# A change to a kernel

A Trainium2 kernel in raw Bass. Each change is traced through the code before it is run; then its result is given, and at the end why.

## The inputs

From the reference program:

~~~python
D_MODEL = 1024
BATCH = 1
SEQ = 1024
DEPTH = 2
GRID_W = 64
CTX_LEN = 256
N_MIXERS = 3
HEAD_DIM = 64
ROT_FREQS = HEAD_DIM // 4
ROPE_THETA = 10000.0
Q_BLOCK = 128
DIFF_HEADS = D_MODEL // (2 * HEAD_DIM)
DIFF_V_DIM = 2 * HEAD_DIM
SWA_Q_HEADS = D_MODEL // HEAD_DIM
SWA_KV_HEADS = 4
SWA_GROUP = SWA_Q_HEADS // SWA_KV_HEADS
WINDOW = 128
FOURIER_GROUPS = 4
FOURIER_GROUP_DIM = D_MODEL // FOURIER_GROUPS
N_GROUPS = 4
EXPERTS_PER_GROUP = 8
N_EXPERTS = N_GROUPS * EXPERTS_PER_GROUP
TOP_K = 2
D_EXPERT = 512
MOE_BLOCK = 128
EPS = 1e-6
NEG_INF = -1e30
kernel_name = 'hybrid_diffusion_trunk_diffattn_swa_fnet_hmoe'
_drawn_inputs = setup_inputs
def setup_inputs(seed: int = 0) -> dict:
    key = jax.random.key(seed)
    ks = iter(jax.random.split(key, 40))
    def nrm(shape, scale):
        return scale * jax.random.normal(next(ks), shape, jnp.float32)
    d = D_MODEL
    n_a = len(range(0, DEPTH, N_MIXERS))
    n_b = len(range(1, DEPTH, N_MIXERS))
    n_f = len(range(2, DEPTH, N_MIXERS))
    return {
        'x': nrm((BATCH, SEQ, d), 1.0),
        'c': nrm((BATCH, d), 1.0),
        'ctx': nrm((BATCH, CTX_LEN, d), 1.0),
        'c_ctx': nrm((d,), 1.0),
        'ada_w': nrm((DEPTH, d, 6 * d), 0.5 * d ** -0.5),
        'ada_b': nrm((DEPTH, 6 * d), 0.02),
        'norm1_g': 1.0 + nrm((DEPTH, d), 0.05),
        'norm2_g': 1.0 + nrm((DEPTH, d), 0.05),
        'a_wqkv': nrm((n_a, d, 3 * DIFF_HEADS * 2 * HEAD_DIM), d ** -0.5),
        'a_wo': nrm((n_a, DIFF_HEADS * DIFF_V_DIM, d), (DIFF_HEADS * DIFF_V_DIM) ** -0.5),
        'a_q_norm': 1.0 + nrm((n_a, HEAD_DIM), 0.05),
        'a_k_norm': 1.0 + nrm((n_a, HEAD_DIM), 0.05),
        'a_lambda_q1': nrm((n_a, HEAD_DIM), 0.1),
        'a_lambda_k1': nrm((n_a, HEAD_DIM), 0.1),
        'a_lambda_q2': nrm((n_a, HEAD_DIM), 0.1),
        'a_lambda_k2': nrm((n_a, HEAD_DIM), 0.1),
        'a_subln_g': 1.0 + nrm((n_a, DIFF_V_DIM), 0.05),
        'b_wqkv': nrm((n_b, d, (SWA_Q_HEADS + 2 * SWA_KV_HEADS) * HEAD_DIM), d ** -0.5),
        'b_wo': nrm((n_b, SWA_Q_HEADS * HEAD_DIM, d), (SWA_Q_HEADS * HEAD_DIM) ** -0.5),
        'b_q_norm': 1.0 + nrm((n_b, HEAD_DIM), 0.05),
        'b_k_norm': 1.0 + nrm((n_b, HEAD_DIM), 0.05),
        'b_sink': nrm((n_b, SWA_Q_HEADS), 0.5),
        'f_wo': nrm((n_f, d, d), d ** -0.5),
        'r_w1': nrm((DEPTH, d, N_GROUPS), d ** -0.5),
        'r_b1': nrm((DEPTH, N_GROUPS), 0.01),
        'r_w2': nrm((DEPTH, N_GROUPS, d, EXPERTS_PER_GROUP), d ** -0.5),
        'r_b2': nrm((DEPTH, N_GROUPS, EXPERTS_PER_GROUP), 0.01),
        'e_w13': nrm((DEPTH, N_EXPERTS, d, 2 * D_EXPERT), d ** -0.5),
        'e_w2': nrm((DEPTH, N_EXPERTS, D_EXPERT, d), D_EXPERT ** -0.5),
    }
def setup_inputs(seed=0):
    import zlib
    import numpy as np
    out = dict(_drawn_inputs(seed))
    spreads = {}
    factors = {'norm1_g': 4.963,
     'a_q_norm': 8.0,
     'a_k_norm': 8.0,
     'a_lambda_q1': 4.972,
     'a_lambda_q2': 8.0,
     'a_lambda_k2': 4.891,
     'a_subln_g': 3.336,
     'b_q_norm': 8.0,
     'b_k_norm': 8.0,
     'b_sink': 8.0,
     'r_b1': 8.0,
     'r_b2': 8.0}
    for name, (base, spread) in spreads.items():
        noise = np.random.default_rng([zlib.crc32(name.encode()), seed]).standard_normal(out[name].shape)
        drawn = base * np.exp(spread * noise) if base else spread * noise
        out[name] = __import__('jax').numpy.asarray(drawn.astype(out[name].dtype))
    for name, factor in factors.items():
        out[name] = (out[name] * factor).astype(out[name].dtype)
    return out
~~~

## The kernel

This version passes the check below. Parts that the changes do not touch are left out, as marked.

~~~python
import math
import concourse.bass as bass
from concourse import mybir
F32 = mybir.dt.float32
BF16 = mybir.dt.bfloat16
F32R = mybir.dt.float32r
I32 = mybir.dt.int32
ALU = mybir.AluOpType
ACT = mybir.ActivationFunctionType
AX = mybir.AxisListType.X
P = 128
D = 1024
KD = D // P
SEQ, CTX = 1024, 256
TX, TC = SEQ // P, CTX // P
TA = TX + TC
NTOK = SEQ + CTX
HALF = 512
HD = 64
# ... lines 20 to 22 left out
NG, EPG = 4, 8
NE = NG * EPG
# ... lines 25 to 39 left out
def build(nc, x, c, ctx, c_ctx, ada_w, ada_b, norm1_g, norm2_g, a_wqkv, a_wo, a_q_norm, a_k_norm,
          a_lambda_q1, a_lambda_k1, a_lambda_q2, a_lambda_k2, a_subln_g, b_wqkv, b_wo, b_q_norm,
          b_k_norm, b_sink, r_w1, r_b1, r_w2, r_b2, e_w13, e_w2, consts, out):
    ds = bass.ds
    nc.disable_value_cache = True
    def dram(name, shape):
        return nc.dram_tensor(name, shape, F32, kind="Internal").ap()
    mod_d = dram("mod_d", [2, 2, 6 * D])
    qk_d = dram("qk_d", [16, 2, P, NTOK])
    xs_d = dram("xs_d", [NTOK, D])
    h2_d = dram("h2_d", [NTOK, D])
    y_d = dram("y_d", [2 * NTOK, D])
    def sb(name, shape, dt=F32):
        return nc.alloc_sbuf_tensor(name, shape, dt)
# ... lines 54 to 63 left out
    subg = sb("subg", [P, 1])
# ... lines 65 to 68 left out
    sinks = sb("sinks", [P, 16])
    negsink = sb("negsink", [P, 16])
    wrt = sb("wrt", [P, 2, KD, NG + NE])
    brt = sb("brt", [P, 2, NG + NE])
    normg = sb("normg", [P, 2, KD])
    mod_a = sb("mod_a", [P, 2, 2, KD])
    mod_b = sb("mod_b", [P, 2, 2, KD])
    logits = sb("logits", [P, TA, NG + NE])
# ... lines 77 to 82 stand in the diff
    arena0_at = (arena0 + 63) // 64 * 64
    limit = nc.sbuf_usable_end
    class Arena:
        def __init__(self, tag, at=None):
            self.tag, self.at = tag, at or arena0_at
        def __call__(self, name, shape, dt=F32):
            size = (4 if dt != BF16 else 2) * math.prod(shape[1:])
            t = nc.alloc_sbuf_tensor_at(f"{self.tag}_{name}", shape, dt, offset=self.at)
            self.at += (size + 63) // 64 * 64
            assert self.at <= limit, (self.tag, name, self.at, limit)
            return t
    psum = nc.alloc_psum_tensor("psum", [P, 8, HALF], F32)
    def sem(name):
        return nc.alloc_semaphore(name)
# ... lines 97 to 102 left out
    class Chain:
        def __init__(self, name):
            self.sem, self.base, self.n = sem(name), 0, 0
        def link(self, eng, ins):
            self.n += 1
            ins.then_inc(self.sem, 1)
            eng.wait_ge(self.sem, self.base + self.n)
        def trips(self, eng, n, body):
            if n == 1:
                return body(0)
            start, self.n = self.base + self.n, 0
            with eng.Fori(0, n) as i:
                per = self.per_trip
                self.base, self.n = start + i * per, 0
                body(i)
                assert self.n == per, (self.n, per)
            self.base, self.n = start + n * per, 0
    dvec, poolc = Chain("s_dve_chain"), Chain("s_pool_chain")
    def trips(eng, n, body, chain=None, links=0):
        if chain is None:
            if n == 1:
                return body(0)
            with eng.Fori(0, n) as i:
                body(i)
            return
        chain.per_trip = links
        chain.trips(eng, n, body)
    def tile_steps(eng, tiles, step, chain=None, links=0):
# ... lines 131 to 133 left out
    def settled(eng, s, value):
        eng.wait_ge(s, value)
        if not isinstance(value, int):
            eng.sem_inc(s_settled, 1)
    s_const, s_small = sem("s_const"), sem("s_small")
# ... lines 139 to 144 left out
    s_px = [sem("s_px0"), sem("s_px1")]
    s_pss, s_prs, s_py0 = sem("s_pss"), sem("s_prs"), sem("s_py0")
    s_pxn, s_ptp, s_pta, s_ptd = sem("s_pxn"), sem("s_ptp"), sem("s_pta"), sem("s_ptd")
    s_pu = sem("s_pu")
    s_pst = [sem("s_pst0"), sem("s_pst1")]
    s_pg = sem("s_pg")
    s_qw = [sem("s_qw0"), sem("s_qw1")]
# ... lines 152 to 154 left out
    s_qst = [sem("s_qst0"), sem("s_qst1")]
# ... lines 156 to 161 left out
    A = Arena("qkv", Q.at)
    qw = A("w", [P, 2, KD, HALF])
# ... lines 164 to 171 left out
    qstg = A("stg", [P, 2, 2, 4, P], F32R)
    after_qkv = A.at
    A = Arena("ada", after_qkv)
    PASS = 4 * HALF
    adaw = A("w", [P, 3, PASS])
    adab = A("b", [P, 6, HALF])
    crow = A("crow", [32, P])
# ... lines 179 to 208 stand in the diff
        if n >= 3:
            sp.wait_ge(s_adarow, n - 2)
        sp.dma_start(adaw[:, n % 3], ada_w[l, k * P:(k + 1) * P, p * PASS:(p + 1) * PASS]).then_inc(s_adaw[n % 3], 16)
# ... lines 212 to 229 stand in the diff
        if l == 0:
            sp.dma_start(crow[0:8, :], c.rearrange("o (k p) -> (o k) p", p=P)).then_inc(s_crow, 16)
# ... lines 232 to 234 left out
            load_x(sp, l, 0)
# ... lines 236 to 243 left out
            for t in range(2, TA):
                load_x(sp, l, t)
                if t == 3:
                    load_qkv(sp, l, 1)
            for chunk in (2, 3, 4):
                load_qkv(sp, l, chunk)
            for n in range(8, 11):
                load_ada(sp, n)
# ... lines 252 to 273 stand in the diff
        p, k = n // 8, n % 8
        if p >= 2 and k == 0:
            pe.wait_ge(s_adasum, 4 * (p - 1))
        pe.wait_ge(s_adaw[n % 3], 16 * (n // 3 + 1))
        for j in range(4):
            ins = nc.tensor.matmul(psum[32 * j:32 * j + 2, cond_bank(p), :], cs[:, :, k], adaw[:, n % 3, j * HALF:(j + 1) * HALF], start=(k == 0), stop=(k == KD - 1))
# ... lines 280 to 285 left out
    def pe_front(pe, l):
        units = UNIT[l]
        def turn(t):
            T = TA * l + t
            pe.wait_ge(s_pxn, T + 1)
            if t >= 2:
                pe.wait_ge(s_pta, T - 1)
                if l == 0:
                    pe.wait_ge(s_ptd, t - 1)
            for k in range(KD):
                ins = nc.tensor.transpose(psum[:, 4 + 2 * (t % 2) + k // 4, (k % 4) * P:(k % 4 + 1) * P], pxn[:, t % 2, k * P:(k + 1) * P], ident)
            ins.then_inc(s_ptp, 1)
        def product(u):
            if u.t == 0:
                pe.wait_ge(s_qw[u.C % 2], 16 * (u.C // 2 + 1))
            if u.chunk == 0:
# ... lines 302 to 309 stand in the diff
            ins.then_inc(s_qacc, 1)
            if u.n + 1 == len(units) or units[u.n + 1].chunk != u.chunk:
                pe.wait_ge(s_qacc, u.U + 1)
                pe.sem_inc(s_qwfree, 1)
        def turn_back(u):
            if not u.heads:
# ... lines 316 to 321 left out
        if l == 0:
            pe.sem_inc(s_qwfree, 2)
# ... lines 324 to 335 left out
        for u in units:
# ... lines 337 to 342 left out
            if u.kind == "v":
                for n in range(8 + 2 * (s - FIRST_V), 10 + 2 * (s - FIRST_V)):
                    pe_cond(pe, n)
# ... lines 346 to 366 stand in the diff
                (lamv[:, 0], a_lambda_q1), (lamv[:, 1], a_lambda_k1), (lamv[:, 2], a_lambda_q2),
                (lamv[:, 3], a_lambda_k2)]
        for dst, src in vecs:
            act.dma_start(dst, src.broadcast_to([P, HD])).then_inc(s_adabias, 16)
        act.wait_ge(s_adazero, 1)
        for l in range(2):
            for j in range(4):
                act.dma_start(adab[32 * j:32 * j + 2, 3 * l:3 * l + 3], ada_b[l:l + 1, :].rearrange("o (p j n) -> j o p n", p=3, j=4)[j].broadcast_to([2, 3, HALF])).then_inc(s_adabias, 16)
    def act_put_mod(act, p):
        act.wait_ge(s_adasum, 4 * (p + 1))
        for j in range(4):
            act.dma_start(mod_d[p // 3, :, p % 3 * PASS + j * HALF:p % 3 * PASS + (j + 1) * HALF], adab[32 * j:32 * j + 2, p]).then_inc(s_adaput, 16)
    def act_front(act, l):
        units = UNIT[l]
        def weigh(t):
            act.wait_ge(s_px[t % 2], px_count(l, t))
            if t >= 2:
                act.wait_ge(s_pxn, TA + t - 1)
                act.wait_ge(s_pst[t % 2], 16 * (t // 2))
            nc.scalar.activation(pu[:, t % 2], py2[:, t % 2, 0], ACT.Copy, scale=wsel[:, 0, t:t + 1]).then_inc(s_py0, 1)
        def square(t):
            if l == 0:
# ... lines 389 to 395 stand in the diff
            s = int(t >= TX)
            act.wait_ge(s_ptp, TA * l + t + 1)
            for k in range(KD if l else KD // 2):
                ins = nc.scalar.activation(hT[:, k, t * P:(t + 1) * P], psum[:, 4 + 2 * (t % 2) + k // 4, (k % 4) * P:(k % 4 + 1) * P], ACT.Identity,
                                           bias=mod_b[:, l, s, k:k + 1], scale=mod_a[:, l, s, k:k + 1])
            ins.then_inc(s_pta, 1)
        def evac(u):
            if not u.heads:
                return
            nb = u.heads // 2
            act.wait_ge(s_qtr, u.R + 3)
            act.wait_ge(s_qst[u.par], 32 * (u.R // 2) + 16)
# ... lines 408 to 414 stand in the diff
                at = (u.chunk - 4) * HALF
                nc.scalar.activation(V[:, u.t, at:at + HALF], psum[:, u.par, :], ACT.Copy).then_inc(s_qaccfree, 1)
            if u.kind == "kv":
                nc.scalar.activation(vstg[:, u.t, :], psum[:, u.par, 256:512], ACT.Copy)
            if u.heads:
                nc.scalar.activation(qsq[:, u.par, 0:u.heads * HD], psum[:, u.par, 0:u.heads * HD], ACT.Square, scale=1 / 8).then_inc(s_qsq, 1)
        if l == 0:
            act.sem_inc(s_qaccfree, 2)
            act.sem_inc(s_qst[0], 16)
            act.sem_inc(s_qst[1], 16)
# ... lines 425 to 438 left out
        for s in range(len(units) + 2):
# ... lines 440 to 445 left out
            if 1 <= s <= len(units):
                take(units[s - 1])
# ... lines 448 to 455 stand in the diff
                        act_put_mod(act, p)
                if v == 20:
# ... lines 458 to 461 left out
        else:
            for par in range(2):
                act.wait_ge(s_pst[par], 16 * (TA // 2))
        for par in range(2):
            act.wait_ge(s_qst[par], 16 + 32 * [40, 66][l] // 2)
    def pool_rstd(pool, dst, src, half, ready, request):
        settled(pool, *request)
        poolc.link(pool, nc.gpsimd.tensor_scalar(src, src, EPS, None, ALU.add))
        nc.gpsimd.tensor_tensor(dst, src, half, ALU.pow).then_inc(ready, 1)
    def pool_front(pool, l):
# ... lines 472 to 474 left out
        def rotate(u):
            if not u.heads:
                return
            heads, par = u.heads, u.par
            pool_rstd(pool, qrs[:, par, 0:heads], qms[:, par, 0:heads], neghalf[:, 0:heads], s_qrs, (s_qms, u.R + 1))
            pool.wait_ge(s_qxn, u.R + 1)
            src = qxn[:, par, 0:heads * HD].rearrange("p (h a b f) -> p h a b f", a=2, b=2, f=16)
# ... lines 482 to 498 left out
    def dve_cond(dve, p):
        dve.wait_ge(s_adarow, 8 * (p + 1))
        for j in range(4):
            rows = slice(32 * j, 32 * j + 2)
            nc.vector.tensor_tensor(adab[rows, p], psum[rows, cond_bank(p), :], adab[rows, p], ALU.add).then_inc(s_adasum, 1)
# ... lines 504 to 527 left out
    def dve_small(dve):
# ... lines 529 to 532 left out
        dve.wait_ge(s_small, n_small)
        nc.vector.tensor_scalar(negsink[:, :], sinks[:, :], -1.0, None, ALU.mult)
        dvec.link(dve, nc.vector.tensor_scalar(subg[:, :], subg[:, :], 1.0 - LAM_INIT, None, ALU.mult))
        dvec.link(dve, nc.vector.tensor_tensor(lamw[:, :, :], lamv[:, 0:4:2], lamv[:, 1:4:2], ALU.mult))
        nc.vector.reduce_sum(lams[:, 0:2], lamw[:, :, :], AX).then_inc(s_lam, 1)
    def dve_lambda(dve):
# ... lines 539 to 550 stand in the diff
            dve.wait_ge(s_px[t % 2], px_count(l, t))
            dve.wait_ge(s_py0, t + 1)
# ... lines 553 to 565 stand in the diff
            for k in range(KD // 2, KD):
                ins = nc.vector.tensor_scalar(hT[:, k, t * P:(t + 1) * P], psum[:, 4 + 2 * (t % 2) + k // 4, (k % 4) * P:(k % 4 + 1) * P],
                                              mod_a[:, l, s, k:k + 1], mod_b[:, l, s, k:k + 1], ALU.mult, ALU.add)
            ins.then_inc(s_ptd, 1)
        def mean(u):
            if u.heads:
                dve.wait_ge(s_qsq, u.R + 1)
                nc.vector.reduce_sum(qms[:, u.par, 0:u.heads], qsq[:, u.par, 0:u.heads * HD].rearrange("p (h d) -> p h d", d=HD), AX).then_inc(s_qms, 1)
        def low(u):
            if u.heads:
                m = u.heads // 2 * P
                dve.wait_ge(s_qhi, u.R + 1)
                nc.vector.tensor_tensor(qstg[:, u.par, 1].rearrange("p b n -> p (b n)")[:, 0:m], psum[:, 2 + u.par, 0:m],
                                        qstg[:, u.par, 0].bitcast(F32).rearrange("p b n -> p (b n)")[:, 0:m], ALU.subtract).then_inc(s_qev, 1)
        def rotate(u):
            if not u.heads:
                return
            n, par, heads = u.heads * HD, u.par, u.heads
            dve.wait_ge(s_qrs, u.R + 1)
            xn3 = qxn[:, par, 0:n].rearrange("p (h d) -> p h d", d=HD)
            nc.vector.tensor_tensor(xn3, psum[:, par, 0:n].rearrange("p (h d) -> p h d", d=HD),
                                    qrs[:, par, 0:heads].unsqueeze(2).broadcast_to([P, heads, HD]), ALU.mult).then_inc(s_qxn, 1)
            dve.wait_ge(s_qxn, u.R + 1)
            dve.sem_inc(s_qaccfree, 1)
# ... lines 590 to 595 left out
        if l == 0:
# ... lines 597 to 600 left out
            dve.sem_inc(s_qtr, 2)
            dve.sem_inc(s_qev, 2)
# ... lines 603 to 611 left out
        else:
            dve_rope(dve, l)
            dve.wait_ge(s_pg, 32)
# ... lines 615 to 644 left out
    s_kq, s_aq = [sem("s_kq0"), sem("s_kq1")], [sem("s_aq0"), sem("s_aq1")]
# ... lines 646 to 650 left out
    A = Arena("out", after_V)
    oT = A("oT", [P, KD, NTOK])
    A = Arena("att0", A.at)
    KQ_AT = A.at
    kT, aq0 = [None, None], [None, None]
    for n in range(2):
        kT[n] = A(f"kT{n}", [P, 2, NTOK], F32R)
        aq0[n] = A(f"q{n}", [P, 2, 2, NTOK], F32R)
        A.at = KQ_AT + (n + 1) * 8 * D * 4
# ... lines 660 to 667 left out
    on = A("on", [P, 2, P])
# ... lines 669 to 674 left out
    A = Arena("att1")
# ... lines 676 to 678 left out
    A = Arena("att1b", KQ_AT)
    prob1 = A("prob", [P, 4, KWID])
    aT1 = A("aT", [P, 2, 10, P])
    assert A.at <= KQ_AT + 8 * D * 4
    wo = nc.alloc_sbuf_tensor_at("wo", [P, KD, D], F32, offset=KQ_AT + 8 * D * 4)
    def load_wo(sp, l):
        for n in range(2):
            sp.dma_start(wo[:, :, n * HALF:(n + 1) * HALF], [a_wo, b_wo][l][0, :, n * HALF:(n + 1) * HALF].rearrange("(k p) n -> p k n", p=P)).then_inc(s_pw[n], 16)
    UNITS0 = [(h, t) for h in range(KD) for t in range(TA)]
    UNITS1 = [(t, j) for t in range(TX) for j in range(KD)]
# ... lines 689 to 702 stand in the diff
            sp.wait_ge(s_score, 2 * TA * (h - 1))
            load_head(sp, h)
        sp.wait_ge(s_score, 2 * TA * (KD - 1))
        load_wo(sp, 0)
    def load_q(sp, t, half):
        src = qk_d[4 * half:4 * half + 4, :, :, t * P:(t + 1) * P]
        for rows in range(2):
# ... lines 710 to 720 stand in the diff
            for half in range(2):
                sp.wait_ge(s_score, 2 * N0 + 2 * (8 * (t - 1) + 4 * half + 4))
                load_q(sp, t, half)
# ... lines 724 to 741 left out
    def pe_att0(pe):
        def scores(n, m):
# ... lines 744 to 746 left out
            buf = (h + 1) % 2
            if t == 0 and m == 0:
                pe.wait_ge(s_kq[buf], 128 * (h // 2 + 1))
# ... lines 750 to 765 left out
        for n, (h, t) in enumerate(UNITS0):
# ... lines 767 to 783 left out
            if ins is None:
                pe.sem_inc(s_turn[2], 1)
            else:
                ins.then_inc(s_turn[2], 1)
            nb = TA if full else TC
# ... lines 789 to 800 left out
    def act_att0(act):
        def expo(n, m):
# ... lines 803 to 806 left out
            nc.scalar.activation(prob0[:, 2 * (n % 2) + m, 0:width], psum[:, 3 * m:3 * m + 3, :].rearrange("p b n -> p (b n)")[:, 0:width], ACT.Exp,
                                 bias=nmax[:, n % 2, m:m + 1], accum_out=den[:, n % 2, m:m + 1]).then_inc(s_exp, 1)
        def square(n):
            act.wait_ge(s_raw, n + 1)
            nc.scalar.activation(osq[:, n % 2], raw[:, n % 2], ACT.Square, scale=P ** -0.5, accum_out=ssq[:, n % 2]).then_inc(s_sumsq, 1)
# ... lines 812 to 816 left out
        for n, (h, t) in enumerate(UNITS0):
# ... lines 818 to 822 left out
            nb = 4 if full else 2
# ... lines 824 to 875 left out
    def pe_att1(pe):
# ... lines 877 to 907 left out
        for n, (t, j) in enumerate(UNITS1):
            keys = key_blocks(t)
            nb = TC + len(keys)
# ... lines 911 to 1010 left out
    A = Arena("post")
    bc = A("bc", [P, 2, 4, D])
    xt = A("xt", [P, 2, D])
    assert A.at <= after_V
    A = Arena("postb", KQ_AT)
    x1 = A("x1", [P, 2, D])
# ... lines 1017 to 1020 left out
    A = Arena("postc", KQ_AT + 16 * D * 4)
# ... lines 1022 to 1024 left out
    def sp_post(sp, l):
        def step(t, par):
            T = TA * l + t
            if l:
                src = xs_d[ds(t * P, P), :]
            else:
                src = ctx[0, (t - TX) * P:(t - TX + 1) * P, :] if isinstance(t, int) and t >= TX else x[0, ds(t * P, P), :]
# ... lines 1032 to 1040 left out
    def pe_post(pe, l):
# ... lines 1042 to 1055 left out
        def step(t, par):
# ... lines 1057 to 1076 left out
    def dve_post(dve, l):
# ... lines 1078 to 1088 left out
        def step(t, par):
# ... lines 1090 to 1115 left out
    def act_post(act, l):
# ... lines 1117 to 1125 left out
        def step(t, par):
# ... lines 1127 to 1136 left out
    def pool_post(pool, l):
        def step(t, par):
# ... lines 1139 to 1146 left out
    s_fbtab = sem("s_fbtab")
    RING = 9
    M = Arena("moe")
    ring = M("ring", [P, RING, 4, D])
# ... lines 1151 to 1160 left out
    A = Arena("route", after_ring)
# ... lines 1162 to 1172 left out
    A = Arena("route1", M.at)
# ... lines 1174 to 1180 left out
    over = A("over", [P, 4])
# ... lines 1182 to 1263 left out
        at = lambda n: slf[:, n, :, 0:nt]
# ... lines 1265 to 1322 left out
    s_used = sem("s_used")
# ... lines 1324 to 1326 left out
        sem(n) for n in ("s_xt", "s_xta", "s_xtd", "s_gate", "s_gu", "s_sil", "s_hh", "s_ht", "s_hte", "s_y0", "s_y1", "s_ya", "s_yd", "s_xz")]
    def units(l):
        out, b, s = [], 0, 0
        for kind in ORDER[l]:
# ... lines 1331 to 1338 left out
    UNITS = [units(0), units(1)]
# ... lines 1340 to 1367 left out
        at = 0
# ... lines 1369 to 1414 left out
        for par in range(2):
# ... lines 1416 to 1420 left out
    def pe_moe(pe, l):
# ... lines 1422 to 1429 left out
        def gate_up(i, w13):
# ... lines 1431 to 1433 left out
            rows = P // parts
            for half in range(2):
# ... lines 1436 to 1438 left out
                for k in range(4):
                    for bank in range(2):
                        for x in range(parts):
                            part = slice(x * rows, (x + 1) * rows)
# ... lines 1443 to 1448 left out
        def down(i, w2):
            pe.wait_ge(s_hte, base + i + 1)
            parts = len(UNITS[l][i][1])
            rows = P // parts
# ... lines 1453 to 1458 left out
            for h in range(2):
                for k in range(4):
                    for x in range(parts):
                        part = slice(x * rows, (x + 1) * rows)
# ... lines 1463 to 1486 left out
    def used_by(l, i, what):
        for pl, pi, w13, w2 in PLAN:
            if pl == l and pi == (i if what == "up" else i + 1):
                return 1 + max((w13 if what == "up" else w2).values())
# ... lines 1491 to 1514 left out
        before = (len(UNITS[0]) + 1 - i % 2) // 2 * l + i // 2
# ... lines 1516 to 1549 left out
        before = counts.get((eng, 0), 0)
# ... lines 1551 to 1555 left out
    def sp_fallback(sp, l):
# ... lines 1557 to 1559 left out
        sp.wait_ge(s_fbtab, l + 1)
        sp.wait_ge(s_used, last - RING + 1)
        if l == 0:
            sp.sem_inc(s_ope, 4)
        def body(b, B):
            e = sp.value_load(exptab[0:1, ds(b + NBIG[l] + NSMALL[l], 1)], min_val=0, max_val=NE - 1)
            settled(sp, s_ope, 4 * B + 4)
            for half in range(2):
                sp.dma_start(ring[:, fallback_slot(l, half)].rearrange("p k f -> p (k f)"),
                             w13v[:, ds(e, 1), 4 * half:4 * half + 4, :].rearrange("p o k f -> p (o k f)")).then_inc(s_ow, 16)
            sp.dma_start(ring[:, fallback_slot(l, 2)].rearrange("p k f -> p (k f)"),
                         w2v[:, ds(e, 1), :, :].rearrange("p o k f -> p (o k f)")).then_inc(s_ow, 16)
        fallback_loop(sp, l, body)
    def pool_fallback(pool, l):
        par = len(UNITS[l]) % 2
        pool.wait_ge(s_xt, 2 * (UBASE[l] + len(UNITS[l]) + l + 1))
        def body(b, B):
            nc.gpsimd.tensor_copy(gidx[:, :], toktab[:, ds(b + FB0[l] + 1, 1)])
            nc.gpsimd.tensor_copy(sidx[:, :], rowtab[:, ds(b + FB0[l], 1)]).then_inc(s_oidx, 1)
            settled(pool, s_oidx, B + 1)
            settled(pool, s_ope, 4 * B + 4)
            pool.indirect_dma_start(xg[:, par], None, h2_d, bass.IndirectOffsetOnAxis(gidx[:, :], 0),
                                    bounds_check=NTOK - 1, oob_is_err=False).then_inc(s_ox, 16)
            settled(pool, s_oea, 3 * B + 6)
            settled(pool, s_oed, 4 * B + 8)
            pool.indirect_dma_start(y_d, bass.IndirectOffsetOnAxis(sidx[:, :], 0), yof[:, :], None,
                                    bounds_check=2 * NTOK - 1, oob_is_err=False).then_inc(s_oys, 16)
            settled(pool, s_oys, 16 * B + 16)
        fallback_loop(pool, l, body)
    def pe_fallback(pe, l):
        nu, base = len(UNITS[l]), UBASE[l]
        par = nu % 2
        pe.wait_ge(s_xta, base + nu + l + 1)
        pe.wait_ge(s_xtd, base + nu + l + 1)
        def body(b, B):
            pe.wait_ge(s_oea, 3 * B + 3)
            pe.wait_ge(s_oed, 4 * B + 4)
            pe.wait_ge(s_ow, 48 * B + 48)
            for half in range(2):
                for k in range(4):
                    for bank in range(2):
                        ins = nc.tensor.matmul(psum[:, bank, :], xT[:, 4 * half + k, :], ring[:, fallback_slot(l, half), k, bank * DE:(bank + 1) * DE],
                                               start=(half + k == 0), stop=(half == 1 and k == 3))
            ins.then_inc(s_ope, 1)
            pe.wait_ge(s_ox, 16 * B + 16)
            cols = xg[:, par].rearrange("p (c k) -> p k c", k=KD)
            for k in range(KD):
                ins = nc.tensor.transpose(psum[:, 2 + k // 4, (k % 4) * P:(k % 4 + 1) * P], cols[:, k], ident)
            ins.then_inc(s_ope, 1)
            pe.wait_ge(s_oed, 4 * B + 5)
            hcols = hh[:, :].rearrange("p (c k) -> p k c", k=4)
            for k in range(4):
                ins = nc.tensor.transpose(psum[:, 4, k * P:(k + 1) * P], hcols[:, k], ident)
            ins.then_inc(s_ope, 1)
            pe.wait_ge(s_oed, 4 * B + 7)
            pe.wait_ge(s_ya, base + nu)
            pe.wait_ge(s_yd, base + nu)
            for h in range(2):
                for k in range(4):
                    ins = nc.tensor.matmul(psum[:, 5 + h, :], hT2[:, k, :], ring[:, fallback_slot(l, 2), k, h * HALF:(h + 1) * HALF], start=(k == 0), stop=(k == 3))
            ins.then_inc(s_ope, 1)
        fallback_loop(pe, l, body)
    def act_fallback(act, l):
        if l == 0:
            act.sem_inc(s_oea, 3)
        def body(b, B):
            act.wait_ge(s_ope, 4 * B + 5)
            nc.scalar.activation(sg[:, :], psum[:, 0, :], ACT.Silu).then_inc(s_oea, 1)
            act.wait_ge(s_ope, 4 * B + 6)
            nc.scalar.activation(xT[:, 0:4, :], psum[:, 2, :].rearrange("p (b n) -> p b n", b=4), ACT.Copy).then_inc(s_oea, 1)
            act.wait_ge(s_ope, 4 * B + 8)
            nc.scalar.activation(yof[:, HALF:], psum[:, 6, :], ACT.Copy).then_inc(s_oea, 1)
        fallback_loop(act, l, body)
    def dve_fallback(dve, l):
        if l == 0:
            dve.sem_inc(s_oed, 4)
        def body(b, B):
            dve.wait_ge(s_oea, 3 * B + 4)
            nc.vector.tensor_tensor(hh[:, :], psum[:, 1, :], sg[:, :], ALU.mult).then_inc(s_oed, 1)
            dve.wait_ge(s_ope, 4 * B + 6)
            nc.vector.tensor_copy(xT[:, 4:8, :], psum[:, 3, :].rearrange("p (b n) -> p b n", b=4)).then_inc(s_oed, 1)
            dve.wait_ge(s_ope, 4 * B + 7)
            nc.vector.tensor_copy(hT2[:, :, :], psum[:, 4, :].rearrange("p (b n) -> p b n", b=4)).then_inc(s_oed, 1)
# ... lines 1643 to 1683 stand in the diff
            for l in range(2):
                for part in (sp_front, sp_att, sp_post):
                    part(sp, l)
                    phase_end(sp)
# ... lines 1688 to 1693 stand in the diff
        def _(pool):
            for l in range(2):
                for part in (pool_front, pool_att, pool_post):
                    part(pool, l)
                    phase_end(pool)
# ... lines 1699 to 1704 stand in the diff
                for part in (pe_front, pe_att, pe_post, pe_route, pe_moe):
                    part(pe, l)
# ... lines 1707 to 1747 left out
def kernel(**inputs):
# ... lines 1749 to 1753 left out
    for name in _INS:
        a = np.ascontiguousarray(inputs[name])
        arrays["in_" + name] = a
        args.append(nc.dram_tensor("in_" + name, a.shape, mybir.dt.from_np(a.dtype), kind="ExternalInput").ap())
    table = constants()
    arrays["in_consts"] = table
    args.append(nc.dram_tensor("in_consts", table.shape, F32, kind="ExternalInput").ap())
    args.append(nc.dram_tensor("out", (1, SEQ, D), F32, kind="ExternalOutput").ap())
# ... lines 1762 to 1764 left out
~~~

## The check

Each version is built for the chip and then run in the instruction-level simulator with its race detector on. The run must end, and the outputs must be finite and agree with the reference within bounds. A version can fail by a data race, a semaphore race, a deadlock, NaN or inf, wrong values, a read of memory that it has not written, or a refusal by the build. The simulator fills memory that was never written with NaN and refuses most reads of bytes that still belong to an earlier tile.

## Change 1, to the kernel above

~~~diff
--- before.py
+++ after.py
@@ -77,6 +77,8 @@
     wsel = sb("wsel", [P, 2, TA])
     rowtab = sb("rowtab", [P, NBT], I32)
     toktab = sb("toktab", [P, NBT], I32)
+    pss = sb("pss", [P, 2])
+    prs = sb("prs", [P, 2])
     exptab = sb("exptab", [P, 40 + NFB], I32)
     blkcount = sb("blkcount", [P, 2], I32)
     arena0 = nc.sbuf_base
@@ -179,30 +181,34 @@
     cs = A("cs", [P, 2, KD])
     A = Arena("prep1", after_qkv)
     vstg = A("vstg", [P, TA, 256])
-    py2 = A("y2", [P, 2, 2, D])
+    A = Arena("tail", arena0_at + 178304)
     pg2 = A("g2", [P, 2, D])
+    pxt1 = A("x1", [P, 2, D])
+    fg = nc.alloc_sbuf_tensor_at("last_g", [P, D], F32, offset=arena0_at + 178304)
+    fxa = nc.alloc_sbuf_tensor_at("last_x", [P, 3, D], F32, offset=arena0_at + 178304 + 4 * D)
     A = Arena("prep")
-    pxt = A("x", [P, 2, D])
     pu = A("u", [P, 2, D])
     pxn = A("xn", [P, 2, D])
     psq = A("sq", [P, 2, D])
-    pss = A("ss", [P, 2])
-    prs = A("rs", [P, 2])
+    pxt0 = nc.alloc_sbuf_tensor_at("prep_x", [P, 2, D], F32, offset=A.at)
+    py2 = A("y2", [P, 2, 2, D])
     assert A.at <= after_V
     WQKV = [a_wqkv[0], b_wqkv[0]]
     class Unit:
-        def __init__(self, l, n, chunk, t, kind, heads, which):
-            self.n, self.chunk, self.t, self.kind, self.heads, self.which = n, chunk, t, kind, heads, which
+        def __init__(self, l, n, chunk, t, kind, heads, which, part):
+            self.n, self.chunk, self.t, self.kind, self.heads, self.which, self.part = n, chunk, t, kind, heads, which, part
             self.U = n + 60 * l
             self.R = n + 40 * l
             self.C = chunk + 6 * l
             self.par = n % 2
+    def part_of(l, chunk):
+        return chunk if l == 0 else [2, 0, 1][chunk]
     UNIT = [[], []]
     for l, sections in enumerate([[("qk", 8, 0, TA), ("qk", 8, 0, TA), ("qk", 8, 1, TA), ("qk", 8, 1, TA), ("v", 0, 0, TA), ("v", 0, 0, TA)],
-                                  [("qk", 8, 0, TX), ("qk", 8, 0, TX), ("kv", 4, 1, TA)]]):
+                                  [("kv", 4, 1, TA), ("qk", 8, 0, TX), ("qk", 8, 0, TX)]]):
         for chunk, (kind, heads, which, nt) in enumerate(sections):
             for t in range(nt):
-                UNIT[l].append(Unit(l, len(UNIT[l]), chunk, t, kind, heads, which))
+                UNIT[l].append(Unit(l, len(UNIT[l]), chunk, t, kind, heads, which, part_of(l, chunk)))
     FIRST_V = 40
     def load_ada(sp, n):
         l, p, k = n // 24, n // 8 % 3, n % 8
@@ -212,18 +218,28 @@
     def load_qkv(sp, l, chunk):
         C = chunk + 6 * l
         sp.wait_ge(s_qwfree, C + 1)
-        sp.dma_start(qw[:, C % 2], WQKV[l].rearrange("(k p) n -> p k n", p=P)[:, :, chunk * HALF:(chunk + 1) * HALF]).then_inc(s_qw[C % 2], 16)
+        sp.dma_start(qw[:, C % 2], WQKV[l].rearrange("(k p) n -> p k n", p=P)[:, :, part_of(l, chunk) * HALF:(part_of(l, chunk) + 1) * HALF]).then_inc(s_qw[C % 2], 16)
     def load_x(sp, l, t):
         if l:
-            src = xs_d[t * P:(t + 1) * P, :]
             if t >= 2:
                 sp.wait_ge(s_pu, t - 1)
-            sp.dma_start(py2[:, t % 2], y_d[t * 2 * P:(t + 1) * 2 * P, :].rearrange("(p c) n -> p c n", c=2)).then_inc(s_px[t % 2], 16)
+            sp.dma_start(pxt1[:, t % 2], xs_d[t * P:(t + 1) * P, :]).then_inc(s_px[t % 2], 16)
         else:
             src = ctx[0, (t - TX) * P:(t - TX + 1) * P, :] if t >= TX else x[0, t * P:(t + 1) * P, :]
             if t >= 2:
                 sp.wait_ge(s_pxn, t - 1)
-        sp.dma_start(pxt[:, t % 2], src).then_inc(s_px[t % 2], 16)
+            sp.dma_start(pxt0[:, t % 2], src).then_inc(s_px[t % 2], 16)
+    def load_y(sp, t):
+        sp.dma_start(py2[:, t % 2], y_d[t * 2 * P:(t + 1) * 2 * P, :].rearrange("(p c) n -> p c n", c=2)).then_inc(s_px[t % 2], 16)
+    def sp_ahead(sp, l):
+        sp.wait_ge(s_fbtab, l + 1)
+        if l == 0:
+            for t in range(2):
+                load_x(sp, 1, t)
+            for s in range(2):
+                sp.dma_start(pg2[:, s], mod_d[0, s:s + 1, 5 * D:].broadcast_to([P, D])).then_inc(s_pg, 16)
+        else:
+            last_ahead(sp)
     def px_count(l, t):
         return 16 * (t // 2 + 1) if l == 0 else 16 * TA // 2 + 32 * (t // 2 + 1)
     def sp_front(sp, l):
@@ -252,22 +268,28 @@
             load_qkv(sp, l, 5)
             for n in range(11, 48):
                 load_ada(sp, n)
-                if n == 24:
+                if n == 28:
                     sp.wait_ge(s_qev, 42)
                     for par in range(2):
                         sp.wait_ge(s_qst[par], 16 + 32 * 20)
-                    load_head(sp, 0)
+                if n >= 28 and n % 2 == 0 and (n - 28) // 2 < 8:
+                    load_head(sp, 0, (n - 28) // 2)
             return
         for t in range(2):
-            load_x(sp, l, t)
-        for s in range(2):
-            sp.dma_start(pg2[:, s], mod_d[0, s:s + 1, 5 * D:].broadcast_to([P, D])).then_inc(s_pg, 16)
+            load_y(sp, t)
         load_qkv(sp, l, 0)
         for t in range(2, TA):
             load_x(sp, l, t)
+            load_y(sp, t)
             if t == 4:
                 load_qkv(sp, l, 1)
         load_qkv(sp, l, 2)
+        for par in range(2):
+            sp.wait_ge(s_pst[par], 16 * (TA // 2))
+            sp.wait_ge(s_qst[par], 16 + 32 * 25)
+        sp_att1_keys(sp)
+        sp.wait_ge(s_qst[0], 16 + 32 * 29)
+        load_q(sp, 0, 0)
     def cond_bank(p):
         return 1 if p == 0 else 4 + p % 2
     def pe_cond(pe, n):
@@ -302,8 +324,6 @@
                 pe.wait_ge(s_pta, TA * l + u.t + 1)
                 if l == 0:
                     pe.wait_ge(s_ptd, u.t + 1)
-            elif l and u.chunk == 2:
-                pe.wait_ge(s_pta, 2 * TA)
             pe.wait_ge(s_qaccfree, u.U + 1)
             for k in range(KD):
                 ins = nc.tensor.matmul(psum[:, u.par, :], hT[:, k, u.t * P:(u.t + 1) * P], qw[:, u.C % 2, k], start=(k == 0), stop=(k == KD - 1))
@@ -346,21 +366,19 @@
                 if s == FIRST_V + 13:
                     pe_columns(pe, 1)
         turn_back(units[-1])
-    def act_small_loads(act):
-        n = 0
-        act.dma_start(sinks[:, :], b_sink.broadcast_to([P, 16])).then_inc(s_small, 16)
-        act.dma_start(subg[:, :], a_subln_g.rearrange("o e -> e o")).then_inc(s_small, 16)
-        n += 32
-        for l in range(2):
-            act.dma_start(wrt[:, l, :, 0:NG], r_w1[l].rearrange("(k p) g -> p k g", p=P)).then_inc(s_small, 16)
-            act.dma_start(brt[:, l, 0:NG], r_b1[l:l + 1, :].broadcast_to([P, NG])).then_inc(s_small, 16)
-            act.dma_start(brt[:, l, NG:], r_b2[l:l + 1].rearrange("o g e -> o (g e)").broadcast_to([P, NE])).then_inc(s_small, 16)
-            n += 48
-            for g in range(NG):
-                act.dma_start(wrt[:, l, :, NG + g * EPG:NG + (g + 1) * EPG],
-                              r_w2[l, g].rearrange("(k p) e -> p k e", p=P)).then_inc(s_small, 16)
-                n += 16
-        return n
+    def act_small_loads(act, step):
+        if step == 0:
+            act.dma_start(sinks[:, :], b_sink.broadcast_to([P, 16])).then_inc(s_small, 16)
+            act.dma_start(subg[:, :], a_subln_g.rearrange("o e -> e o")).then_inc(s_small, 16)
+            for l in range(2):
+                act.dma_start(brt[:, l, 0:NG], r_b1[l:l + 1, :].broadcast_to([P, NG])).then_inc(s_small, 16)
+                act.dma_start(brt[:, l, NG:], r_b2[l:l + 1].rearrange("o g e -> o (g e)").broadcast_to([P, NE])).then_inc(s_small, 16)
+        elif step in (1, 2):
+            act.dma_start(wrt[:, step - 1, :, 0:NG], r_w1[step - 1].rearrange("(k p) g -> p k g", p=P)).then_inc(s_small, 16)
+        elif step < 3 + 2 * NG:
+            l, g = (step - 3) // NG, (step - 3) % NG
+            act.dma_start(wrt[:, l, :, NG + g * EPG:NG + (g + 1) * EPG],
+                          r_w2[l, g].rearrange("(k p) e -> p k e", p=P)).then_inc(s_small, 16)
     n_small = 16 * (2 + 2 * (3 + NG))
     def act_first_loads(act):
         vecs = [(gains[:, 0], a_q_norm), (gains[:, 1], a_k_norm), (gains[:, 2], b_q_norm), (gains[:, 3], b_k_norm),
@@ -389,7 +407,7 @@
                 act.wait_ge(s_px[t % 2], px_count(l, t))
             else:
                 act.wait_ge(s_pu, t + 1)
-            nc.scalar.activation(psq[:, t % 2], (pu if l else pxt)[:, t % 2], ACT.Square, scale=1 / 32, accum_out=pss[:, t % 2:t % 2 + 1]).then_inc(s_pss, 1)
+            nc.scalar.activation(psq[:, t % 2], (pu if l else pxt0)[:, t % 2], ACT.Square, scale=1 / 32, accum_out=pss[:, t % 2:t % 2 + 1]).then_inc(s_pss, 1)
             if l:
                 act.dma_start(xs_d[t * P:(t + 1) * P, :], pu[:, t % 2]).then_inc(s_pst[t % 2], 16)
         def put(t):
@@ -408,7 +426,7 @@
             nc.scalar.activation(qstg[:, u.par, 0, 0:nb], psum[:, 2 + u.par, 0:nb * P].rearrange("p (b n) -> p b n", b=nb), ACT.Copy).then_inc(s_qhi, 1)
             act.wait_ge(s_qev, u.R + 3)
             for part in range(2):
-                act.dma_start(qk_d[4 * u.chunk:4 * u.chunk + nb, part, :, u.t * P:(u.t + 1) * P].rearrange("h p n -> p h n"), qstg[:, u.par, part, 0:nb].bitcast(F32)).then_inc(s_qst[u.par], 16)
+                act.dma_start(qk_d[4 * u.part:4 * u.part + nb, part, :, u.t * P:(u.t + 1) * P].rearrange("h p n -> p h n"), qstg[:, u.par, part, 0:nb].bitcast(F32)).then_inc(s_qst[u.par], 16)
         def take(u):
             act.wait_ge(s_qacc, u.U + 1)
             if u.kind == "v":
@@ -448,8 +466,8 @@
             if s >= 2:
                 evac(units[s - 2])
             if l == 0:
-                if s == 12:
-                    assert act_small_loads(act) == n_small
+                if 12 <= s < FIRST_V:
+                    act_small_loads(act, s - 12)
                 v = s - FIRST_V
                 for p, at in ((1, 6), (2, 10), (4, 18), (5, 21)):
                     if v == at:
@@ -539,12 +557,6 @@
         dve.wait_ge(s_lam, 2)
         dvec.link(dve, nc.vector.tensor_tensor(neglam[:, :], lams[:, 3:4], lams[:, 2:3], ALU.subtract))
         dvec.link(dve, nc.vector.tensor_scalar(neglam[:, :], neglam[:, :], -LAM_INIT, None, ALU.add))
-    def dve_combine(dve, t, xt, yt, ut, wt, g2):
-        dvec.link(dve, nc.vector.tensor_copy(wt, wsel[:, :, ds(t, 1)].rearrange("p c o -> p (c o)")))
-        dvec.link(dve, nc.vector.tensor_scalar(ut, yt[:, 0], wt[:, 0:1], None, ALU.mult))
-        dvec.link(dve, nc.vector.scalar_tensor_tensor(ut, yt[:, 1], wt[:, 1:2], ut, ALU.mult, ALU.add))
-        dvec.link(dve, nc.vector.tensor_tensor(ut, ut, g2, ALU.mult))
-        return nc.vector.tensor_tensor(ut, xt, ut, ALU.add)
     def dve_front(dve, l):
         units = UNIT[l]
         def combine(t):
@@ -553,13 +565,13 @@
             u = pu[:, t % 2]
             dvec.link(dve, nc.vector.scalar_tensor_tensor(u, py2[:, t % 2, 1], wsel[:, 1, t:t + 1], u, ALU.mult, ALU.add))
             dvec.link(dve, nc.vector.tensor_tensor(u, u, pg2[:, int(t >= TX)], ALU.mult))
-            nc.vector.tensor_tensor(u, pxt[:, t % 2], u, ALU.add).then_inc(s_pu, 1)
+            nc.vector.tensor_tensor(u, pxt1[:, t % 2], u, ALU.add).then_inc(s_pu, 1)
         def norm(t):
             T = TA * l + t
             dve.wait_ge(s_prs, T + 1)
             if t >= 2:
                 dve.wait_ge(s_ptp, T - 1)
-            nc.vector.tensor_scalar(pxn[:, t % 2], (pu if l else pxt)[:, t % 2], prs[:, t % 2:t % 2 + 1], None, ALU.mult).then_inc(s_pxn, 1)
+            nc.vector.tensor_scalar(pxn[:, t % 2], (pu if l else pxt0)[:, t % 2], prs[:, t % 2:t % 2 + 1], None, ALU.mult).then_inc(s_pxn, 1)
         def put(t):
             s = int(t >= TX)
             dve.wait_ge(s_ptp, t + 1)
@@ -689,14 +701,16 @@
     N0, FULL0 = len(UNITS0), KD * TX
     def full_before(n):
         return n // TA * TX + min(n % TA, TX)
-    def load_head(sp, h):
+    def load_head(sp, h, only=None):
         buf = (h + 1) % 2
         for part in range(2):
             for m in range(2):
-                sp.dma_start(kT[buf][64 * part:64 * part + 64, m].bitcast(F32), qk_d[KD + h, part, 64 * m:64 * m + 64, :]).then_inc(s_kq[buf], 16)
+                if only in (None, 2 * part + m):
+                    sp.dma_start(kT[buf][64 * part:64 * part + 64, m].bitcast(F32), qk_d[KD + h, part, 64 * m:64 * m + 64, :]).then_inc(s_kq[buf], 16)
         for rows in range(2):
             for m in range(2):
-                sp.dma_start(aq0[buf][64 * rows:64 * rows + 64, m].bitcast(F32), qk_d[h, :, 64 * m:64 * m + 64, :].rearrange("x d n -> d x n")).then_inc(s_kq[buf], 16)
+                if only in (None, 4 + 2 * rows + m):
+                    sp.dma_start(aq0[buf][64 * rows:64 * rows + 64, m].bitcast(F32), qk_d[h, :, 64 * m:64 * m + 64, :].rearrange("x d n -> d x n")).then_inc(s_kq[buf], 16)
     def sp_att0(sp):
         load_head(sp, 1)
         for h in range(2, KD):
@@ -710,11 +724,11 @@
             for m in range(2):
                 sp.dma_start(aq1[64 * rows:64 * rows + 64, half, m].bitcast(F32).rearrange("d u x n -> d (u x) n"),
                              src[:, :, 64 * m:64 * m + 64, :].rearrange("u x d n -> d (u x) n")).then_inc(s_aq[half], 16)
-    def sp_att1(sp):
-        load_q(sp, 0, 0)
+    def sp_att1_keys(sp):
         for part in range(2):
             for m in range(2):
                 sp.dma_start(kall[64 * part:64 * part + 64, m:4:2].bitcast(F32), qk_d[8:10, part, 64 * m:64 * m + 64, :].rearrange("h d n -> d h n")).then_inc(s_kq[0], 16)
+    def sp_att1(sp):
         load_q(sp, 0, 1)
         load_wo(sp, 1)
         for t in range(1, TX):
@@ -1643,41 +1657,60 @@
             dve.wait_ge(s_ope, 4 * B + 8)
             nc.vector.tensor_copy(yof[:, 0:HALF], psum[:, 5, :]).then_inc(s_oed, 1)
         fallback_loop(dve, l, body)
-    s_fin = [sem(f"s_fin{n}") for n in range(4)]
-    s_fx, s_fst, s_fg = sem("s_fx"), [sem(f"s_fst{n}") for n in range(4)], sem("s_fg")
+    s_fin, s_fyin = [sem("s_fin0"), sem("s_fin1")], [sem(f"s_fyin{n}") for n in range(4)]
+    s_fw, s_fm, s_fx, s_fxp, s_fg = sem("s_fw"), sem("s_fm"), sem("s_fx"), sem("s_fxp"), sem("s_fg")
+    s_fst = sem("s_fst")
     A = Arena("last")
-    fx = A("x", [P, 4, D])
     fy = A("y", [P, 4, 2, D])
-    fu = A("u", [P, 4, D])
-    fg = A("g", [P, D])
-    fw = A("w", [P, 2, 2])
+    fu = A("u", [P, TX, D])
+    fxb = nc.alloc_sbuf_tensor_at("last_xb", [P, 5, D], F32, offset=arena0_at + 6 * 4 * D * 4)
+    def last_x(t):
+        return fxa[:, t] if t < 3 else fxb[:, t - 3]
+    def last_ahead(sp):
+        for t in range(3):
+            sp.dma_start(fxa[:, t], xs_d[t * P:(t + 1) * P, :]).then_inc(s_fin[0], 16)
+        sp.dma_start(fg[:, :], mod_d[1, 0:1, 5 * D:].broadcast_to([P, D])).then_inc(s_fg, 16)
+        sp.wait_ge(s_used, used_by(1, len(UNITS[1]) - 1, "down"))
+        for t in range(3, TX):
+            sp.dma_start(fxb[:, t - 3], xs_d[t * P:(t + 1) * P, :]).then_inc(s_fin[1], 16)
     def sp_last(sp):
-        for s in s_fst:
-            sp.sem_inc(s, 16)
-        def body(i):
-            for n in range(4):
-                t = 4 * i + n
-                sp.wait_ge(s_fst[n], 16 * i + 16)
-                sp.dma_start(fx[:, n], xs_d[ds(t * P, P), :]).then_inc(s_fin[n], 16)
-                sp.dma_start(fy[:, n], y_d[ds(t * 2 * P, 2 * P), :].rearrange("(p c) n -> p c n", c=2)).then_inc(s_fin[n], 16)
-        trips(sp, TX // 4, body)
+        for t in range(TX):
+            if t >= 4:
+                sp.wait_ge(s_fm, t - 3)
+            sp.dma_start(fy[:, t % 4], y_d[t * 2 * P:(t + 1) * 2 * P, :].rearrange("(p c) n -> p c n", c=2)).then_inc(s_fyin[t % 4], 16)
+    def act_last(act):
+        for t in range(TX):
+            act.wait_ge(s_fyin[t % 4], 16 * (t // 4 + 1))
+            nc.scalar.activation(fu[:, t], fy[:, t % 4, 0], ACT.Copy, scale=wsel[:, 0, t:t + 1]).then_inc(s_fw, 1)
+            if t >= 2:
+                store_out(act, t - 2)
+        store_out(act, TX - 2)
+        store_out(act, TX - 1)
+        act.wait_ge(s_fst, 16 * TX)
+    def store_out(act, t):
+        if t % 2:
+            act.wait_ge(s_fx, t // 2 + 1)
+        else:
+            act.wait_ge(s_fxp, t // 2 + 1)
+        act.dma_start(out[0, t * P:(t + 1) * P, :], fu[:, t]).then_inc(s_fst, 16)
     def dve_last(dve):
         dve.wait_ge(s_fg, 16)
-        def body(i):
-            for n in range(4):
-                dve.wait_ge(s_fin[n], 32 * (i + 1))
-                dve_combine(dve, 4 * i + n, fx[:, n], fy[:, n], fu[:, n], fw[:, n % 2], fg[:, :]).then_inc(s_fx, 1)
-        trips(dve, TX // 4, body, dvec, 16)
-    def act_last(act):
-        act.dma_start(fg[:, :], mod_d[1, 0:1, 5 * D:].broadcast_to([P, D])).then_inc(s_fg, 16)
-        def body(i):
-            for n in range(4):
-                t = 4 * i + n
-                act.wait_ge(s_fx, t + 1)
-                act.dma_start(out[0, ds(t * P, P), :], fu[:, n]).then_inc(s_fst[n], 16)
-        trips(act, TX // 4, body)
-        for n in range(4):
-            act.wait_ge(s_fst[n], 16 + 16 * (TX // 4))
+        for t in range(TX):
+            dve.wait_ge(s_fw, t + 1)
+            u = fu[:, t]
+            dvec.link(dve, nc.vector.scalar_tensor_tensor(u, fy[:, t % 4, 1], wsel[:, 1, t:t + 1], u, ALU.mult, ALU.add))
+            nc.vector.tensor_tensor(u, u, fg[:, :], ALU.mult).then_inc(s_fm, 1)
+            if t % 2:
+                dve.wait_ge(s_fm, t + 1)
+                dve.wait_ge(s_fin[0], 48)
+                dve.wait_ge(s_fin[1], 80)
+                nc.vector.tensor_tensor(u, last_x(t), u, ALU.add).then_inc(s_fx, 1)
+    def pool_last(pool):
+        pool.wait_ge(s_fin[0], 48)
+        pool.wait_ge(s_fin[1], 80)
+        for t in range(0, TX, 2):
+            pool.wait_ge(s_fm, t + 1)
+            nc.gpsimd.tensor_tensor(fu[:, t], last_x(t), fu[:, t], ALU.add).then_inc(s_fxp, 1)
     with nc.Block() as block:
         @block.sync
         def _(sp):
@@ -1688,6 +1721,7 @@
                 sp_moe_first(sp, l)
                 phase_end(sp)
                 sp_moe(sp, l)
+                sp_ahead(sp, l)
                 phase_end(sp)
             sp_last(sp)
         @block.gpsimd
@@ -1699,6 +1733,7 @@
                 phase_end(pool)
                 pool_moe(pool, l)
                 phase_end(pool)
+            pool_last(pool)
         @block.tensor
         def _(pe):
             for l in range(2):
~~~

### Trace

1. Hunks in order.
- `pss`, `prs` move from the prep arena to persistent SBUF.
- Prep is relaid: `tail` (`pg2`, `pxt1`, with `fg`/`fxa` over them) at +178304; `pxt0` and `py2` share an address. `Unit.part` and `part_of` are added, and layer 1 puts kv first.
- `load_qkv` columns; `load_x` split into `load_x`/`load_y`; new `sp_ahead`.
- `sp_front`: head 0 loads in eight pieces; layer 1 loads keys and first queries early.
- `product` loses a `s_pta` wait.
- `act_small_loads` spread over s = 12 and up.
- `square`, `norm`, `combine` use the new names; `evac` uses `u.part`; `dve_combine` goes.
- `load_head(only)`, `sp_att1_keys`.
- The last stage is rewritten with `s_fyin`, `s_fw`, `s_fm`, `s_fxp` and a Pool part.

2. Does prep still fit? `pu`, `pxn`, `psq` take 3 x 8192 = 24576; `py2` takes 16384, ending at 40960. The post arena asserts `A.at <= after_V` with `bc` 32768 + `xt` 8192 = 40960 from the same base, so `after_V` is at least that. `pxt0` lies at 24576..32768, used only in layer 0, and `py2` only in layer 1. V writes begin at unit 40, after units 0 to 9 waited for `s_pta`, which follows `s_pxn` and its reads of `pxt0`. The fit is exact and legal.

3. Tail space: 178304 + 16384 = 194688 above `arena0_at`. The Arena assert covers it, and `fg` + `fxa` end at the same byte. The persistent total cannot be formed. The moe arena's end is in omitted lines; the ring alone is 9 x 16384 = 147456, and the constant leaves 30848 for the other moe buffers. The ones printed by use (`xg`, `xT`, `sg`, `hh`, `hT2`, `yof`) come to about 22 KiB. No printed line contradicts the constant. `route1` sits at `M.at`, and `sp.wait_ge(s_fbtab, l + 1)` guards the tail against route work during moe.

4. Layer 1 `s_px`: layer 0 leaves 5 x 16 = 80 per parity. `sp_ahead` adds 16 to each, and `load_y(0)`, `load_y(1)` bring 112. `px_count(1,0)` is 80 + 32 = 112, so both transfers must have landed. For t=2, `load_x` waits `s_pu` >= 1, meaning `combine(0)` finished with `pxt1[0]` and `py2[0]`; ACT's read of `py2` precedes through `s_py0`. Then 144 = `px_count(1,2)`. At t=8 the wait is `s_pu` >= 7 and the count 80 + 160. `pg2` gives `s_pg` 32, as `dve.wait_ge(s_pg, 32)` needs.

5. Is `xs_d` written before `sp_ahead` reads it? Post writes it two phases earlier. Its store sources lie in arena bytes that the ring later overwrites, so the stores should be drained by then; the exact wait is left out.

6. Reordered layer 1. Chunk 0 takes columns 1024..1535, and `evac` writes `qk_d[8:10]` with nb = 2. Chunks 1 and 2 write parts 0 and 1, rows 0:4 and 4:8. Units: 10 + 8 + 8 = 26, so `[40, 66]` still holds. C = 6, 7, 8 wait `s_qwfree` 7, 8, 9; buffer 0 for C=8 waits for the end of chunk C=6, which needs only tiles that SP has already queued. The removed `elif` covered tiles 8 and 9 when kv came last; now `u.chunk == 0` waits `s_pta` for every t in 0..9. `turn` pacing is in omitted lines, but layer 0's chunk 0 has ten tiles too.

7. Early `kall`. Does it overwrite live prep data? `kall` and `aq1` are 20480 + 16384 bytes; their arena starts at `arena0_at`, over prep. SP waits `s_pst[par]` >= 80, which drains the `pu` stores, and `s_qst` >= 16 + 32·25 on both parities. Units R = 40..49 give five per parity after layer 0's twenty, so all kv stores have landed. Unit 9's store follows `s_pta`, `s_ptp`, `s_pxn`, `s_pss`, so `pxn`, `psq`, `py2`, `pu` are finished. `pss`/`prs` would lie near there had they stayed. `evac` waits 32·(R//2)+16 before each pair, so no later store fills the count.

8. `load_q(sp, 0, 0)` reads rows 0:4 at t = 0, written by unit n = 10, R = 50, complete at 16 + 32·26. The wait asks 29, reached after R = 56. Units still storing touch other columns or rows. `s_aq[0]` gets the same 64. V is unused in layer 1, so it does not conflict with `aq1` there.

9. Head 0 in pieces: n = 28, 30, ..., 42 gives `only` 0..7; k parts match 0..3, query parts 4..7. Eight transfers give 128 on `s_kq[1]`, what `128 * (h // 2 + 1)` demands. The buffer guard precedes the first piece. Ada rows from n = 8 on do not hold back units 0..39, so no cycle.

10. Small loads: step 0 has 2 + 4 = 6, steps 1 and 2 one each, steps 3..10 one each: 16, and `n_small` is 256. Could `dve_small` wait inside a window that ACT needs DVE to pass? ACT issues the last at s = 22 and needs DVE for `s_qev` along the way. A call to `dve_small` near s = 14 would deadlock. Its place is in omitted lines; lambda work otherwise shows up at v = 20, past `FIRST_V`, so nothing printed makes the cycle.

11. `last_ahead`: `fxb` at 98304..118784 covers ring slot 6 and part of 7. SP waits `used_by(1, last, "down")`, so planned weights there are consumed. Fallback weights live in `fallback_slot(1, 0..2)`, whose values are omitted; if they were 6 or 7 this would race with PE's last fallback block. The offset skips slots 4 and 5 although `fy` and `fu` end at slot 4, which fits fallback slots lying below 6. `fxa` follows `s_fbtab` 2, with `pg2`/`pxt1` dead since front. `fg` gives `s_fg` 16.

12. Last stage. t=0: SP loads `fy[0]`; ACT waits 16, writes `fu[0]`, `s_fw` 1; DVE accumulates, links, multiplies, `s_fm` 1; Pool adds, `s_fxp` 1. t=1: DVE waits `s_fm` 2 and adds, `s_fx` 1. SP at t=4 waits `s_fm` 1, so both readers of `fy[0]` are done. At t=7, `s_fyin[3]` 32 and `s_fm` 4 are right. ACT stores 0 after issuing activation 2, waiting `s_fxp` 1, which needs from ACT only `s_fw` 1: no cycle. Odd t=7 waits `s_fx` 4. `s_fin` totals 48 and 80 match three and five loads, awaited by both adders. `s_fst` ends at 128.

13. Operands: Pool touches only SBUF, which the Trainium skill requires since GpSimd has no PSUM access. DVE's two inputs all start at partition 0. The DVE read-after-write has a semaphore wait, by `dvec.link` and by `dve.wait_ge(s_fm, t + 1)`; the skill says the DRAIN alone would not do. `s_fbtab`, `load_q` and `last_ahead` resolve when the block bodies run. Removed `fw`, `fx` have no printed reader.

14. Weighing: every printed count, order and extent agrees. The riskiest new access is the `kall` load over prep bytes during front, closed by `sp.wait_ge(s_qst[par], 16 + 32 * 25)` with the `s_pst` wait. What remains are the unseen `fallback_slot` values and the place of `dve_small`; neither is shown at fault. The forecast is a pass.

Verdict before the run: it passes the check (chance of passing: 77 in 100).

### Result

The version passed the check.

## Why change 1 passed

A near version failed with a data race:

~~~text
RaceCondition: Single-core race (core 0)
WRITE(prep1_y2_66) without proper synchronization with prior op WRITE(tail_g2_67) that updates s_pg to 16, but this WRITE only waited on s_pg >= 0. Both are SDMA packets (numbered per (queue, engine) ring, over the whole run, in the order their producers registered them): prior is packets on HWDGE queue of SP (qSPDynamicHW) engines 0,1,2,3,4,5,6,7,8,9,10,11,12,13,14,15 (#263 on engine 0); current is packets on HWDGE queue of SP (qSPDynamicHW) engines 0,1,2,3,4,5,6,7,8,9,10,11,12,13,14,15 (#266 on engine 0): same ring (engine 0), but no packet from #263 up to (not including) #266 carries DMB or [cut]
[cut]
~~~

From that version to this one:

~~~diff
--- before.py
+++ after.py
@@ -78,4 +78,6 @@
     rowtab = sb("rowtab", [P, NBT], I32)
     toktab = sb("toktab", [P, NBT], I32)
+    pss = sb("pss", [P, 2])
+    prs = sb("prs", [P, 2])
     exptab = sb("exptab", [P, 40 + NFB], I32)
     blkcount = sb("blkcount", [P, 2], I32)
@@ -180,5 +182,4 @@
     A = Arena("prep1", after_qkv)
     vstg = A("vstg", [P, TA, 256])
-    py2 = A("y2", [P, 2, 2, D])
     A = Arena("tail", arena0_at + 178304)
     pg2 = A("g2", [P, 2, D])
@@ -187,10 +188,9 @@
     fxa = nc.alloc_sbuf_tensor_at("last_x", [P, 3, D], F32, offset=arena0_at + 178304 + 4 * D)
     A = Arena("prep")
-    pxt0 = A("x", [P, 2, D])
     pu = A("u", [P, 2, D])
     pxn = A("xn", [P, 2, D])
     psq = A("sq", [P, 2, D])
-    pss = A("ss", [P, 2])
-    prs = A("rs", [P, 2])
+    pxt0 = nc.alloc_sbuf_tensor_at("prep_x", [P, 2, D], F32, offset=A.at)
+    py2 = A("y2", [P, 2, 2, D])
     assert A.at <= after_V
     WQKV = [a_wqkv[0], b_wqkv[0]]
@@ -286,7 +286,8 @@
         load_qkv(sp, l, 2)
         for par in range(2):
+            sp.wait_ge(s_pst[par], 16 * (TA // 2))
             sp.wait_ge(s_qst[par], 16 + 32 * 25)
         sp_att1_keys(sp)
-        sp.wait_ge(s_qst[0], 16 + 32 * 30)
+        sp.wait_ge(s_qst[0], 16 + 32 * 29)
         load_q(sp, 0, 0)
     def cond_bank(p):
~~~

The place most easily broken is layer 1's early prefetch. `sp_ahead` fills `pg2` and `pxt1` in the `tail` arena before the front, and `load_y` fills `py2` later with no wait on `s_pg`. On one SP queue, issue order does not order two DMA writes; the skill's DMA page says only a completion semaphore does. Nothing orders the pair, so their bytes must be disjoint.

In the near version `py2 = A("y2", [P, 2, 2, D])` followed `vstg` from `after_qkv`. The message names `prep1_y2` and `tail_g2`: the `y2` write waited only on `s_pg >= 0` where the `g2` write raises it to 16. That report means the buffers overlapped; `after_qkv` is not printed, so the amount cannot be formed.

This version deletes that line and allocates `py2` in `prep`, after `pu`, `pxn` and `psq`, at 24576 to 40960 from the arena start. `tail` starts at 178304, so the pair no longer touches.

Within `prep`, the only buffer that `py2` shares bytes with is `pxt0` (24576 to 32768), which only layer 0 uses, as `(pu if l else pxt0)` shows. The assert `A.at <= after_V` holds its end. Inside layer 1, reuse is closed by `sp.wait_ge(s_pu, t - 1)` ahead of each later `load_y`.

On a chip. No chip run of this version is shown, and a pass in the simulator leaves that open.

The trace in hindsight. The forecast was right. Steps 2 and 3 decided it: they put `py2` at 24576 to 40960 and `tail` at 178304, but never set the `py2` and `pg2` writes side by side, and step 14 named the `kall` load as riskiest. Step 2's "exact" fit, step 3's moe total, step 5's store drain, steps 7 and 8 on where `kall` and `aq1` lie, step 10's place of `dve_small` and step 11's `fallback_slot` values rested on left-out lines. The pass settles the space, `dve_small` and step 5 doubts for this run; the slot doubt only as far as the run reached the fallback.

To carry over. When a change prefetches into a new fixed-offset buffer ahead of other loads, compare its byte range with every buffer written later without a wait on that prefetch's semaphore; sharing the issuing queue does not order the two writes.
